# A change to a kernel

A Trainium2 kernel in raw Bass. Each change is traced through the code before it is run; then its result is given, and at the end why.

## The inputs

From the reference program:

~~~python
D_MODEL = 1024
BATCH = 1
SEQ = 512
DEPTH = 2
DEC_BATCH = 8
DEC_SEQ = 1
PAST_LEN = 2048
PAGE_SIZE = 128
EPS = 1e-6
N_SUB = 3
MACARON_W = 0.5
D_FF = 2816
HG_HEADS = 8
HG_KEY = 128
HG_VAL = 128
HG_WIDTH = HG_HEADS * HG_VAL
HG_CHUNK = 64
SSM_HEADS = 16
SSM_HEAD_DIM = 64
SSM_INNER = SSM_HEADS * SSM_HEAD_DIM
SSM_GROUPS = 4
SSM_STATE = 128
SSM_CONV = 4
SSM_CONV_CH = SSM_INNER + 2 * SSM_GROUPS * SSM_STATE
SSM_CHUNK = 64
AB_SIZES = (HG_HEADS * HG_KEY, HG_HEADS * HG_KEY, HG_WIDTH, HG_WIDTH, SSM_INNER, SSM_CONV_CH, SSM_HEADS)
AB_IN = sum(AB_SIZES)
AB_OUT = HG_WIDTH + SSM_INNER
MLA_HEADS = 16
MLA_Q_RANK = 512
MLA_KV_RANK = 256
MLA_NOPE = 128
MLA_ROPE = 64
MLA_V = 128
MLA_SCALE = (MLA_NOPE + MLA_ROPE) ** -0.5
ROPE_THETA = 10000.0
Q_BLOCK = 128
kernel_name = "hgrn2_ssd_mla_macaron_adaln_step"
F32 = jnp.float32
~~~

The reference program's inputs, by name, type and shape:

~~~text
x_prompt: float32 [1, 512, 1024]
x_sample: float32 [8, 1, 1024]
c_prompt: float32 [1, 1024]
c_sample: float32 [8, 1024]
state_hgrn: float32 [8, 8, 128, 128]
state_ssm: float32 [8, 16, 128, 64]
state_conv: float32 [8, 3, 2048]
cache_ckv: float32 [160, 128, 256]
cache_kpe: float32 [160, 128, 64]
page_table: int32 [8, 16]
ada_w: float32 [2, 1024, 9216]
ada_b: float32 [2, 9216]
norm_pre: float32 [2, 3, 1024]
norm_post: float32 [2, 3, 1024]
ffn_wg: float32 [2, 2, 1024, 2816]
ffn_wu: float32 [2, 2, 1024, 2816]
ffn_wd: float32 [2, 2, 2816, 1024]
w_in_ab: float32 [1024, 7184]
w_out_ab: float32 [2048, 1024]
hg_lb_logits: float32 [3, 1024]
hg_norm: float32 [1024]
ssm_conv_w: float32 [4, 2048]
ssm_conv_b: float32 [2048]
ssm_dt_bias: float32 [16]
ssm_a_log: float32 [16]
ssm_d: float32 [16]
ssm_norm: float32 [1024]
mla_w_dq: float32 [1024, 512]
mla_g_q: float32 [512]
mla_w_uq: float32 [512, 3072]
mla_w_dkv: float32 [1024, 320]
mla_g_kv: float32 [256]
mla_w_uk: float32 [256, 16, 128]
mla_w_uv: float32 [256, 16, 128]
mla_w_o: float32 [2048, 1024]
~~~

## The kernel

This version passes the check below. Parts that the changes do not touch are left out, as marked.

~~~python
from contextlib import ExitStack
import numpy as np
import concourse.bass as bass
from concourse import mybir
F32 = mybir.dt.float32
F32R = mybir.dt.float32r
BF16 = mybir.dt.bfloat16
I32 = mybir.dt.int32
ALU = mybir.AluOpType
ACT = mybir.ActivationFunctionType
AX_X = mybir.AxisListType.X
P = 128
D = 1024
DC = D // P
NP_ = 512
NB = 8
# ... lines 17 to 28 left out
HD = 64
MH = 16
RC = 2
ROPE = 64
PAGE = 128
NPAGE = 16
PAST = PAGE * NPAGE
QR_ = 32
QUARTERS = P // QR_
# ... lines 38 to 40 left out
PAGE_W = 4 * PAGE + 64
SCALE = float((128 + 64) ** -0.5)
NEG = -1e30
# ... lines 44 to 54 left out
def constants():
# ... lines 56 to 72 left out
    half = ROPE // 2
# ... lines 74 to 82 left out
    own = np.full((QR_, NB, NB), NEG)
# ... lines 84 to 120 left out
def build_program(nc, A, O):
    ctx = ExitStack()
    with ctx:
        def sb(name, shape, dt=F32):
# ... lines 125 to 131 left out
        def sem(name):
            return ctx.enter_context(nc.semaphore(name))
        PS = ctx.enter_context(nc.psum_tensor("PS", [P, 8, 512], F32))
# ... lines 135 to 140 left out
        Y, (HH,) = shared("sub_out", DC * T, [("hid_hi", [P, DC, T], F32R)])
        H, Y = (t[:, :].rearrange("p (a b) -> p a b", a=DC) for t in (H, Y))
# ... lines 143 to 147 left out
        W, (_, E0L, E1B, _, E1H) = shared(
            "weight_ring", 2 * WS * P,
            [("ring0", [P, 2 * DC * P], F32), ("early0_rest", [P, DC * P], BF16), ("early1_bf", [P, DC * P], BF16),
             ("ring1", [P, 2 * DC * P], F32), ("early1_hi", [P, DC * P], F32R)])
# ... lines 152 to 166 left out
        BIG, (GH_, GB, GL, MST), (_, OCH, OCB), (_, MIX_IN, _, GHB, GHL, GWL) = shared(
            "arena", 23600,
            [("gu_hi", [P, FC, T], F32R), ("gu_bf", [P, FC, T], BF16), ("gu_rest", [P, FC, T], BF16),
             ("mod_space", [P, 3 * P + 2 * DC * NSEQ], F32)],
            [("heads", [P, 2 * DC, T], F32), ("heads_hi", [P, 2 * DC, T], F32R), ("heads_bf", [P, 2 * DC, T], BF16)],
            [("hgrn_heads", [P, DC, T], F32), ("mixer_in", [P, DC, T], F32),
# ... lines 173 to 176 left out
        def const(name, rows=P):
# ... lines 178 to 182 left out
        class Arena:
            def __init__(self, t, start=0):
                self.t, self.at = t, start
            def take(self, *shape, rows=P):
                n = int(np.prod(shape))
                ap = self.t[0:rows, self.at:self.at + n]
                self.at += n
                assert self.at <= self.t.shape[1], self.at
                if len(shape) == 1:
                    return ap
                names = "abcd"[:len(shape)]
                return ap.rearrange(f"p ({' '.join(names)}) -> p {' '.join(names)}",
                                    **{k: v for k, v in zip(names, shape)})
        NORMED = Arena(BIG).take(DC, T)
        ar = Arena(MST)
# ... lines 198 to 200 left out
        ar = Arena(BIG)
        OC = ar.take(16, T)
# ... lines 203 to 223 left out
        yar = Arena(Y.rearrange("p a b -> p (a b)"))
# ... lines 225 to 231 left out
        ar = Arena(BIG, mix0)
# ... lines 233 to 267 left out
        assert ar.at <= HGRN_END
        SEG = EV[:, :, 0:NP_]
        yar = Arena(Y.rearrange("p a b -> p (a b)"))
        SM0 = yar.take(NB, GH, HD)
        CEX = yar.take(GH, NP_)
        SUU = CEX.rearrange("p a b -> p (a b)")[:, 0:2 * T].rearrange("p (a b) -> p a b", a=2)
        EAA = const("spare")[:, 0:16 * NB]
        ar = Arena(BIG, mix0)
        GQ = ar.take(4)
        GKV = ar.take(RC)
        CKV = ar.take(RC, T)
        KPE = ar.take(T)
        QL = ar.take(RC, MH, NB)
        QPS = ar.take(MH, NB, rows=ROPE)
        OL = ar.take(RC, MH, NB)
        CKVS = ar.take(RC, P, rows=NB)
        mla0 = ar.at
        CQ = Y[:, 0:4, :]
        CQH, CQB, CQL = HH[:, 4:8, :], GHB[:, 0:4, :], GHL[:, 0:4, :]
        QPE = H
        TMP = ar.take(T)
# ... lines 289 to 295 stand in the diff
        SMX = ar.take(2, 4)
        SNB = ar.take(2, 4)
        SRS = ar.take(2, 4)
# ... lines 299 to 302 left out
        def weights_of(qb):
            start = qb * (qb + 1) // 2 * P
            return PR[:, start:start + (qb + 1) * P]
        QLB = ar.take(RC, QR_)
        QPB = ar.take(2, QR_)
        PTD = ar.take(4, P)
        PTO = ar.take(QR_, rows=NB)
        DST = ar.take(10)
        ROW = ar.take(QR_ + P, rows=1)
        PD = ar.take(4, PAGE)
        PDO = ar.take(NB, rows=QR_)
        OP = ar.take(RC * P)
        WF = W[:, :, :].rearrange("p a b -> p (a b)")
        HEAD_W = 8 * P
        MLA_CONST = _COLS["neg"][1]
        war = Arena(WF, 2 * HEAD_W)
        yar = Arena(Y.rearrange("p a b -> p (a b)"))
# ... lines 320 to 329 stand in the diff
        const_in = sem("const_in")
        wait_passed = sem("wait_passed")
        w_arrived = [sem("w_arrived0"), sem("w_arrived1")]
# ... lines 333 to 439 left out
        m_cks = sem("m_cks")
        p_qc = sem("p_qc")
        p_perm = sem("p_perm")
# ... lines 443 to 452 stand in the diff
        p_pn = sem("p_pn")
        p_pt = sem("p_pt")
        p_ptc = sem("p_ptc")
        p_o = sem("p_o")
# ... lines 457 to 465 stand in the diff
        p_kv = sem("p_kv")
        p_kvc = sem("p_kvc")
        b_bc = sem("b_bc")
# ... lines 469 to 487 left out
        def pair(bank, cols=HT, rows=P):
# ... lines 489 to 491 left out
        def apart(eng):
            eng.sem_inc(wait_passed, 1)
# ... lines 494 to 497 left out
        GROUPS = {}
# ... lines 499 to 570 left out
        def _(sp):
            sp.dma_start(CT[:, :], A["const"]).then_inc(const_in, 16)
            sp.dma_start(X[:, :, :], A["x"]).then_inc(const_in, 16)
            sp.dma_start(CR, A["c"]).then_inc(const_in, 16)
            sp.dma_start(ADB[:, :, :], A["ada_b"]).then_inc(const_in, 16)
            sp.dma_start(NPRE[:, :, :], A["norm_pre"]).then_inc(const_in, 16)
            sp.dma_start(NPOST[:, :, :], A["norm_post"]).then_inc(const_in, 16)
            sp.dma_start(TABLE[:, :], A["page_table"]).then_inc(const_in, 16)
            def load(base, i, jj, tiles, src):
                slot = (base + jj) % 2
                sp.wait_ge(w_free, i * 2 + (base + jj + 1))
                sp.dma_start(W[:, slot, 0:tiles * P], src).then_inc(w_arrived[slot], 16)
# ... lines 583 to 587 left out
            def down(s, src, tiles, first):
# ... lines 589 to 591 left out
                def ada(i, jj):
                    if s < 5:
                        sp.wait_ge(mod_sums, i * 2 + ((s + 1) * 8 + jj + 1))
                        sp.dma_start(AD[:, :], A["ada_w"][i * 2 + ((s + 1) * 8 + jj)]).then_inc(ada_arrived, 16)
                if s == 1:
                    weights(0, 0)
                    weights(0, 1)
                    sp.wait_ge(part_done, ssm_group(SG_ - 1, 5) + 3)
# ... lines 600 to 612 left out
            for layer in range(2):
                ffn_up(layer * 3, layer * 2)
                down(layer * 3, A["ffn_wd"], FC, layer * 2 * DC)
                if layer == 0:
                    with sp.Fori(0, HG) as h:
                        for jj in range(2):
                            load(LOADS["hgrn"], h, jj, 16, A["w_hgrn"][h * 2 + jj])
                    with sp.Fori(0, SG_) as g:
                        for jj in range(2):
                            load(LOADS["ssm"], g, jj, 24, A["w_ssm"][g * 2 + jj])
                    down(1, A["w_out_ab"], 16, 0)
                else:
                    base = LOADS["latent"]
                    load(base, 0, 0, 16, A["mla_dq"][0])
                    load(base, 0, 1, 16, A["mla_dq"][1])
                    load(base, 0, 2, 24, A["mla_dkv"])
                    with sp.Fori(0, MH // 4) as i:
                        for jj in range(2):
                            load(LOADS["pairs"], i, jj, 24, A["mla_pairs"][i * 2 + jj])
                    base = LOADS["heads"]
                    sp.wait_ge(w_free, base + 2)
                    def head_weights(i, jj):
                        slot = (base + jj) % 2
                        sp.wait_ge(w_free, i * 2 + (base + jj + 1))
                        sp.dma_start(WF[:, slot * HEAD_W:(slot + 1) * HEAD_W],
# ... lines 638 to 647 stand in the diff
                        for jj in range(2):
                            pages_of(i, jj)
                            head_weights(i, jj + 2)
                    for jj in range(2):
                        pages_of(NB // 2 - 1, jj)
                    sp.wait_ge(k_free[0], NB // 2 + 1)
                    sp.wait_ge(w_free, LOADS["uv"] + 2)
# ... lines 655 to 660 stand in the diff
        @block.gpsimd
        def _(pool):
            pool.sem_inc(s_stored, 1)
            pool.sem_inc(st_ok, 1)
            pool.sem_inc(cv_ok, 1)
            pool.wait_ge(part_done, after_down(0))
            pool.wait_ge(acc_ready, 2)
            pool.dma_start(LB, A["lb_logits"]).then_inc(vec_in, 16)
            pool.dma_start(HVEC[:, 2, :], A["hg_norm"]).then_inc(vec_in, 16)
            pool.dma_start(CT2[:, :], A["mixer_const"]).then_inc(vec_in, 16)
            pool.dma_start(MSK[:, :, :], A["masks"]).then_inc(vec_in, 16)
            with pool.Fori(0, HG) as h:
                pool.wait_ge(h_done, h + 1)
                apart(pool)
                pool.dma_start(S0, A["state_hgrn"][h]).then_inc(s_loaded, 16)
                pool.wait_ge(h_s, h + 1)
                apart(pool)
                pool.dma_start(O["hgrn_prompt"][h], ST[:, NCH - 1, :]).then_inc(out_stored, 16)
                pool.wait_ge(s_new, h + 1)
                apart(pool)
                pool.dma_start(O["hgrn_sample"][h], S0).then_inc(out_stored, 16)
                pool.wait_ge(out_stored, h * 32 + 32)
                pool.sem_inc(s_stored, 1)
            pool.wait_ge(stage_done, 3 * HGRN_DONE)
            for dst, name in ((CW, "conv_w"), (DSK, "ssm_d"), (SNW, "ssm_norm"), (DTW, "w_dt"), (SMS[:, 0:2], "ssm_small")):
                pool.dma_start(dst, A[name]).then_inc(g_in, 16)
            pool.dma_start(STC, A["state_conv"][0]).then_inc(st_cin, 16)
            for g in range(SG_):
                pool.wait_ge(g_done, g + 1)
                pool.dma_start(SM0, A["state_ssm"][g]).then_inc(st_in, 16)
# ... lines 691 to 696 left out
                pool.sem_inc(cv_ok, 1)
                pool.wait_ge(g_conv, g * 4 + 4)
                if g + 1 < SG_:
                    pool.dma_start(STC, A["state_conv"][g + 1]).then_inc(st_cin, 16)
# ... lines 701 to 705 left out
                pool.sem_inc(st_ok, 1)
            pool.wait_ge(part_done, after_down(3))
            pool.wait_ge(acc_ready, 8)
            pool.dma_start(GQ, A["mla_gq"]).then_inc(m_cks, 16)
            pool.dma_start(GKV, A["mla_gkv"]).then_inc(m_cks, 16)
            pool.dma_start(CT2[:, MLA_CONST:], A["mixer_const"][:, MLA_CONST:]).then_inc(m_cks, 16)
            pool.wait_ge(m_norm, 4)
            pool.dma_start(O["ckv"], CKV).then_inc(out_stored, 16)
            pool.dma_start(O["kpe"], KPE[0:ROPE, :]).then_inc(out_stored, 16)
# ... lines 715 to 721 left out
        def _(pe):
            fence = fencer(pe)
            pe.sem_inc(w_free, 2)
# ... lines 725 to 937 left out
            def hgrn():
# ... lines 939 to 941 left out
                def head(h, more):
# ... lines 943 to 1033 left out
            def ssm():
# ... lines 1035 to 1039 left out
                product(0, [DTW[:, k, :] for k in range(DC)], rows_of(MIX_IN, DC), rows=16).then_inc(d_pe, 1)
# ... lines 1041 to 1053 left out
                def group_of_heads(g, more):
# ... lines 1055 to 1099 left out
                    for j in range(GH):
                        lo = (j % 2) * HD
# ... lines 1102 to 1128 left out
            def mla():
# ... lines 1130 to 1154 left out
                for c in range(3):
                    pe.wait_ge(m_copy, c + 2)
                    product(2 * (c + 1), tiles(slot, c * DC, DC), rows_of(H, DC)).then_inc(m_proj, 1)
                    if c == 0:
                        pe.wait_ge(m_copy, 4)
                        product(0, [ONES] * 4, rows_of(Y[:, 4:8, :], 4)).then_inc(m_ss, 1)
# ... lines 1161 to 1167 left out
                def queries(i, jj):
# ... lines 1169 to 1182 left out
                    for hh in range(2):
                        for r in range(RC):
                            last = pe.matmul(PS[:, 1, 3 * P + (hh * 2 + r) * NB:3 * P + (hh * 2 + r + 1) * NB],
                                             ukt[:, hh, r * P:(r + 1) * P], OC[:, i * 4 + (jj * 2 + hh), NP_:T],
                                             start=True, stop=True)
                    last.then_inc(p_ql, 1)
                def key_piece(n, hh):
                    if hh == 0:
                        w_ready(pe, LOADS["heads"], 0, n)
                    pe.wait_ge(p_kvc, 4 * n + 2 * hh)
                    for k in range(RC):
                        first = (LOADS["heads"] + n) % 2 * HEAD_W + (hh * 2 + k) * P
                        last = pe.matmul(PS[:, 4, :], WF[:, first:first + P], CKV[:, k, 0:NP_],
                                         start=(k == 0), stop=(k == RC - 1))
                    last.then_inc(p_kv, 1)
                def value_piece(n, half):
# ... lines 1199 to 1204 stand in the diff
                                             CKV[:, k, c * CH:(c + 1) * CH], uv[:, k, :],
                                             start=(k == 0), stop=(k == RC - 1))
                    last.then_inc(p_kv, 1)
# ... lines 1208 to 1221 stand in the diff
                        for qb in range(kb, 4):
                            last = pe.transpose(PS[:, kb, (qb - kb) * P:(qb - kb + 1) * P],
                                                weights_of(qb)[:, kb * P:(kb + 1) * P], IDENT)
                    last.then_inc(p_pt, 1)
                def mixed(n, hh):
                    pe.wait_ge(p_kvc, 4 * n + 4)
                    pe.wait_ge(p_ptc, n * 2 + hh + 1)
                    for kb in range(4):
                        last = pe.matmul(PS[:, 0, kb * P:NP_], VT[n % 2][:, kb, hh, :], keys_of(kb),
                                         start=(kb == 0), stop=(kb == 3))
# ... lines 1232 to 1242 stand in the diff
                                              start=(part == 0), stop=False)
                                else:
                                    half = part - RC
                                    pe.matmul(out[:, half * 64:half * 64 + 64], QPB[:, half, :],
                                              page[:, 4 * PAGE:4 * PAGE + 64], start=False, stop=(half == 1))
                    own = PS[0:QR_, 7, 256:256 + NB]
                    for r in range(RC):
                        pe.matmul(own, QLB[:, r, :], CKV[:, r, NP_:T], start=(r == 0), stop=False)
                    pe.matmul(own, QPB[0:ROPE, 0, :], KPE[0:ROPE, NP_:T], start=False, stop=True).then_inc(b_sc, 1)
# ... lines 1252 to 1270 stand in the diff
                    pe.wait_ge(b_row, n + 1)
                    pe.matmul(PS[:, 7, 392:393], ROW[:, QR_:QR_ + P], ONES[0:1, 0:1], start=True, stop=True)                        .then_inc(b_bc, 1)
                    pe.wait_ge(b_ex, n + 1)
                    for j in range(4):
                        pe.transpose(PS[:, 5, j * P:(j + 1) * P], PD[:, j, :], IDENT)
                    pe.transpose(PS[0:NB, 6, 0:QR_], PDO, IDENT[0:QR_, 0:QR_]).then_inc(b_pt, 1)
# ... lines 1277 to 1283 left out
                    if more:
                        key_piece(n + 1, 1)
# ... lines 1286 to 1291 left out
                    for r in range(RC):
# ... lines 1293 to 1295 left out
                with pe.Fori(0, MH // 4) as i:
                    for jj in range(2):
                        queries(i, jj)
# ... lines 1299 to 1304 stand in the diff
                last.then_inc(m_perm, 1)
                keep_busy(2, 10)
                for half in range(2):
                    key_piece(0, half)
                    value_piece(0, half)
# ... lines 1310 to 1314 left out
                for hh in range(8):
                    for k in range(RC):
                        last = pe.matmul(PS[:, 0, hh * NB:(hh + 1) * NB], W[:, slot, (k * 8 + hh) * P:(k * 8 + hh + 1) * P],
                                         OL[:, k, hh, :], start=(k == 0), stop=(k == RC - 1))
                last.then_inc(u_o, 1)
                pe.wait_ge(u_o, 1)
                pe.sem_inc(w_free, 1)
                slot = w_ready(pe, LOADS["uv"], 0, 1)
                for hh in range(8):
                    for k in range(RC):
                        last = pe.matmul(PS[:, 1, hh * NB:(hh + 1) * NB], W[:, slot, (k * 8 + hh) * P:(k * 8 + hh + 1) * P],
                                         OL[:, k, 8 + hh, :], start=(k == 0), stop=(k == RC - 1))
                last.then_inc(u_o, 1)
                pe.wait_ge(u_o, 2)
                pe.sem_inc(w_free, 1)
# ... lines 1330 to 1346 left out
        def _(act):
# ... lines 1348 to 1359 left out
            def pre_squares(n, hf, chunks):
                for c in chunks:
                    if n:
                        act.wait_ge(x_ready, piece(n - 1, hf, c))
                    act.activation(Y[:, c, side(hf)], X[:, c, side(hf)], ACT.Square).then_inc(pre_sq, 1)
# ... lines 1365 to 1370 left out
            def normed(n, hf, c):
                cols = prompt_half(hf)
# ... lines 1373 to 1382 left out
                if n == 1:
                    act.drain()
                    act.activation(GHB[:, c, side(hf)], dst[:, c, side(hf)], ACT.Copy).then_inc(bf_ready, 1)
            def cut_parts(src, hi, bf):
                act.activation(hi, src, ACT.Copy).then_inc(w_hi_ready, 1)
                act.activation(bf, src, ACT.Copy).then_inc(w_bf_ready, 1)
# ... lines 1389 to 1458 left out
            def down(s):
                stage, mixer = ("down", s), s % 3 == 1
                base, loads, _ = GROUPS[stage]
# ... lines 1462 to 1504 left out
                if mixer:
                    for c in range(2 * DC):
                        if c % DC == 0:
                            cut(0, 0, c // DC)
                        if c % 2:
                            act.activation(OCH[:, c, :], OC[:, c, :], ACT.Copy).then_inc(oc_hi, 1)
                        act.activation(OCB[:, c, :], OC[:, c, :], ACT.Copy).then_inc(oc_bf, 1)
# ... lines 1512 to 1526 left out
            def hgrn():
# ... lines 1528 to 1548 left out
                def head(h, more):
# ... lines 1550 to 1561 left out
                    act.activation(two(VF), pair(6), ACT.Copy).then_inc(h_vf, 1)
# ... lines 1563 to 1565 left out
                    act.activation(VV.rearrange("p a b -> p (a b)"), PS[:, 6, :], ACT.Copy).then_inc(h_v, 1)
# ... lines 1567 to 1575 left out
                    act.activation(KDT.rearrange("p a b -> p (a b)"), PS[:, 4, :], ACT.Copy).then_inc(h_kdt, 1)
# ... lines 1577 to 1593 left out
            def ssm():
# ... lines 1595 to 1609 left out
                act.sem_inc(g_r, 1)
                def raw(g, c, ahead=0):
                    act.wait_ge(part_done, ssm_group(g, c) + (6 * ahead + 3))
                    act.activation(two(XR[:, c, :]), pair(XBANK[c]), ACT.Copy).then_inc(g_raw, 1)
                act.wait_ge(cv_ok, 1)
                raw(0, 0)
                def group_of_heads(g, more):
# ... lines 1617 to 1627 left out
                    act.activation(BTK.rearrange("p a b -> p (a b)"), PS[:, 6, :], ACT.Copy).then_inc(g_btk, 1)
# ... lines 1629 to 1635 left out
                    for j in range(GH):
                        act.wait_ge(g_seg, g * 4 + (j + 1))
                        act.activation(SEG[:, j, :], SEG[:, j, :], ACT.Exp).then_inc(g_sege, 1)
                        if j == 1:
                            projected(g, 5)
                            act.activation(two(GZ[:, 1, :]), pair(ZBANK[1]), ACT.Copy).then_inc(g_zraw, 1)
# ... lines 1642 to 1661 left out
            def mla():
# ... lines 1663 to 1668 left out
                for c in range(4):
                    act.wait_ge(m_proj, c + 1)
                    if c % 2:
                        act.sem_inc(w_free, 1)
                    act.activation(two(CQ[:, c, :]), pair(2 * c), ACT.Copy)
                    act.activation(two(Y[:, 4 + c, :]), pair(2 * c), ACT.Square).then_inc(m_copy, 1)
# ... lines 1675 to 1687 left out
                def queries(i, jj, more):
                    n = i * 2 + jj
                    for c in range(3):
# ... lines 1691 to 1694 left out
                        act.activation(two(dst), pair(QBANK[c]), ACT.Copy).then_inc(p_qc, 1)
# ... lines 1696 to 1703 left out
                for c in range(4):
                    last = act.activation(CQB[:, c, :], CQ[:, c, :], ACT.Copy)
                last.then_inc(m_copy, 1)
                act.wait_ge(m_proj, 7)
                act.sem_inc(w_free, 1)
                act.activation(two(QR), pair(6), ACT.Copy).then_inc(m_copy, 1)
                act.wait_ge(m_ss, 2)
                inv_rms(m_root, RC * P)
# ... lines 1712 to 1714 left out
                        queries(i, jj, True)
                for jj in range(2):
                    queries(MH // 4 - 1, jj, jj == 0)
# ... lines 1718 to 1724 stand in the diff
                        act.sem_inc(w_free, 1)
                    act.activation(VT[jj % 2][:, 2 * half:2 * half + 2].rearrange("p a b c -> p (a b c)"), PS[:, 4, :],
                                   ACT.Copy).then_inc(p_kvc, 1)
                def exponentials(i, jj, hh):
                    for at, qb in enumerate((3, 2, 1, 0)):
                        act.wait_ge(p_mx, i * 16 + (jj * 8 + hh * 4 + at + 1))
                        act.activation(weights_of(qb), PS[:, qb, 0:(qb + 1) * P], ACT.Exp,
                                       bias=SNB[:, hh, qb:qb + 1], scale=SCALE,
                                       accum_out=SRS[:, hh, qb:qb + 1]).then_inc(p_pr, 1)
                def transposed(i, jj, hh):
                    act.wait_ge(p_pt, i * 4 + (jj * 2 + hh + 1))
                    for kb in range(4):
                        last = act.activation(keys_of(kb), PS[:, kb, 0:NP_ - kb * P], ACT.Copy)
                    last.then_inc(p_ptc, 1)
                def mixed(i, jj, hh):
                    act.wait_ge(p_o, i * 4 + (jj * 2 + hh + 1))
                    act.activation(OC[:, i * 4 + (jj * 2 + hh), 0:NP_], PS[:, 0, :], ACT.Copy).then_inc(p_oc, 1)
# ... lines 1742 to 1747 stand in the diff
                                   scale=SCALE, accum_out=DST[:, 4:5])
                    act.activation(PDO, PDO, ACT.Exp, bias=DST[0:QR_, 3:4], scale=SCALE,
                                   accum_out=DST[0:QR_, 5:6])
                    act.drain().then_inc(b_ex, 1)
                    if more:
                        key_piece(i, jj + 1, 0)
                    mixed(i, jj, 0)
                    act.wait_ge(b_pt, n + 1)
                    act.activation(PTD.rearrange("p a b -> p (a b)"), PS[:, 5, :], ACT.Copy)
                    act.activation(PTO, PS[0:NB, 6, 0:QR_], ACT.Copy).then_inc(b_ptc, 1)
                    act.wait_ge(b_all, n + 1)
                    act.activation(DST[:, 9:10], DST[:, 2:3], ACT.Exp, bias=DST[:, 8:9], scale=SCALE).then_inc(b_w, 1)
# ... lines 1760 to 1771 stand in the diff
                    key_piece(0, 0, half)
                    value_piece(0, 0, half)
                with act.Fori(0, MH // 4 - 1) as i:
# ... lines 1775 to 1780 left out
                for n in range(2):
                    act.activation(OC[:, 8 * n:8 * n + 8, NP_:T],
                                   PS[:, n, 0:8 * NB].rearrange("p (a b) -> p a b", a=8), ACT.Copy)
# ... lines 1784 to 1804 left out
        def _(dve):
            fence = fencer(dve)
            tt, ts, stt = dve.tensor_tensor, dve.tensor_scalar, dve.scalar_tensor_tensor
            dve.sem_inc(mod_sums, 1)
            dve.sem_inc(gu_taken, 2)
            dve.sem_inc(y_taken, 2)
            dve.sem_inc(part_done, 2)
            dve.sem_inc(p_oc, 2)
            dve.sem_inc(p_qc, 3)
            dve.sem_inc(p_qp, 1)
            dve.sem_inc(p_qlt, 1)
            dve.sem_inc(h_done, 1)
            dve.sem_inc(h_ptk, 2)
            def bcast(ap, axis, n):
                ap = ap.unsqueeze(axis)
                shape = list(ap.shape)
                shape[axis] = n
                return ap.to_broadcast(shape)
            def mod_copy(s, i, jj):
                dve.wait_ge(mod_sums, i * 2 + (s * 8 + jj + 2))
                if s == 0:
                    dve.sem_inc(w_free, 1)
# ... lines 1827 to 1845 left out
            def add_half(s, hf):
# ... lines 1847 to 1849 left out
                if hf:
                    dve.sem_inc(y_taken, 1)
            def cut_of(stage):
                base = LOADS[stage]
                def cut(i, jj, j):
# ... lines 1855 to 1858 left out
                    tt(WL_[:, buf, 0:n], W[:, slot, j * DC * P:j * DC * P + n], WH[:, buf, 0:n].bitcast(F32),
                       ALU.subtract).then_inc(w_rest_ready, 1)
                    if j == per_load(stage) - 1:
                        dve.drain()
                        dve.wait_ge(w_bf_ready, g + 1)
                        dve.sem_inc(w_free, 1)
# ... lines 1865 to 1875 left out
            def pre_norm(n, hf):
                ffn = n % 3 != 1
                dst = NORMED if ffn else MIX_IN if n == 1 else H
                cols, past = prompt_half(hf), slice(NP_, T)
# ... lines 1880 to 1895 left out
                def scaled(c):
# ... lines 1897 to 1899 left out
                    else:
                        tt(dst[:, c, cols], X[:, c, cols], R[:, cols], ALU.mult).then_inc(xr_ready, 1)
                scaled(0)
                scaled(1)
                for c in range(DC):
                    if n != 4:
                        dve.wait_ge(hid_ready, piece(n, hf, c))
                    if ffn:
                        stt(HL[:, c, cols], dst[:, c, cols], MOD[:, c, 0:1], HH[:, c, cols].bitcast(F32), ALU.add,
                            ALU.subtract).then_inc(rest_ready, 1)
# ... lines 1910 to 1916 left out
            def post_norm(s, hf):
                past = slice(NP_, T)
                cols = prompt_half(hf)
# ... lines 1920 to 1924 left out
                for c in range(0, DC, 2):
# ... lines 1926 to 1928 left out
                    for cc in range(c, c + 2):
                        tt(X[:, cc, side(hf)], X[:, cc, side(hf)], Y[:, cc, side(hf)], ALU.add).then_inc(x_ready, 1)
            def cut_rest(g, src, rest, hi):
                dve.wait_ge(w_hi_ready, g + 1)
                tt(rest, src, hi.bitcast(F32), ALU.subtract).then_inc(w_rest_ready, 1)
            def cut_pair(s, n):
# ... lines 1935 to 1943 left out
                dve.sem_inc(w_free, 1)
            def ffn_up(s, f):
                cut, cut_next = cut_of(("up", s)), cut_of(("down", s))
                def finish(i, jj):
# ... lines 1948 to 1955 left out
                    tt(GL[:, n, :], gu, GH_[:, n, :].bitcast(F32), ALU.subtract).then_inc(gu_ready, 1)
# ... lines 1957 to 1980 left out
            def down(s):
# ... lines 1982 to 1994 left out
                def tail():
# ... lines 1996 to 1998 left out
                    if groups == 3:
# ... lines 2000 to 2003 left out
                        dve.sem_inc(w_free, 1)
# ... lines 2005 to 2014 left out
                if s % 3 == 1:
                    for c in range(2 * DC):
# ... lines 2017 to 2023 left out
                        tt(OCL[:, c, :], OC[:, c, :], OCH[:, c, :].bitcast(F32), ALU.subtract).then_inc(oc_rest, 1)
# ... lines 2025 to 2034 left out
            def ssm_cut(g, c, ahead=0):
# ... lines 2036 to 2038 left out
                if c % 3 == 2:
                    dve.drain()
                    dve.wait_ge(w_bf_ready, ssm_group(g, c) + (6 * ahead + 1))
                    dve.sem_inc(w_free, 1)
            def hgrn_cut(h, c, ahead=0):
# ... lines 2044 to 2046 left out
                if c in (QUERY, GATE):
                    dve.drain()
                    dve.wait_ge(w_bf_ready, hgrn_group(h, c) + (4 * ahead + 1))
                    dve.sem_inc(w_free, 1)
            def hgrn():
# ... lines 2052 to 2066 left out
                tt(LB, LB, bcast(LMX, 1, 3), ALU.subtract).then_inc(lb_exp, 1)
# ... lines 2068 to 2093 left out
                def head(h, more):
# ... lines 2095 to 2097 left out
                    tt(KD.rearrange("p (a b) -> p a b", b=CH), B4[:, :, CH - 1:CH].to_broadcast([P, NCH, CH]), B4,
                       ALU.subtract).then_inc(h_d, 1)
                    for n, m in enumerate(LEVELS):
# ... lines 2101 to 2104 left out
                        tt(d[:, :, 0, :], ref, b[:, :, 0, :], ALU.subtract).then_inc(h_d, 1)
# ... lines 2106 to 2131 left out
                    for n in range(1 + len(LEVELS)):
# ... lines 2133 to 2142 left out
                        if n == 0:
                            tt(AB, src, bcast(const("fold")[:, 0:QR_], 1, NCH), ALU.mult).then_inc(h_ptk, 1)
# ... lines 2145 to 2181 left out
            def ssm():
# ... lines 2183 to 2214 left out
                dve.sem_inc(g_done, 1)
# ... lines 2216 to 2329 left out
            def mla():
# ... lines 2331 to 2344 left out
                def pair_of_heads(i, jj, more):
# ... lines 2346 to 2350 left out
                    rotate(QPE[:, n, :], 4).then_inc(p_qp, 1)
# ... lines 2352 to 2361 left out
                    dve.sem_inc(w_free, 1)
# ... lines 2363 to 2375 left out
                rotate(KPE, 4).then_inc(m_norm, 1)
# ... lines 2377 to 2385 left out
                def row_max(n, hh, qb):
                    dve.wait_ge(p_sc, n * 8 + (hh * 4 + 4 - qb))
# ... lines 2388 to 2392 left out
                    ts(SNB[:, hh, qb:qb + 1], SMX[:, hh, qb:qb + 1], -SCALE, None, ALU.mult).then_inc(p_mx, 1)
                def normalise(n, hh, qb):
                    p = weights_of(qb)
                    dve.wait_ge(p_pr, n * 8 + (hh * 4 + 4 - qb))
                    dve.reciprocal(SRI[:, hh, qb:qb + 1], SRS[:, hh, qb:qb + 1])
                    dve.drain()
                    ts(p, p, SRI[:, hh, qb:qb + 1], None, ALU.mult).then_inc(p_pn, 1)
# ... lines 2400 to 2405 left out
                def queries(b):
                    dve.tensor_copy(QLB[:, :, 0:MH], QL[:, :, :, b])
                    dve.tensor_copy(QPB[0:ROPE, 0, 0:MH], QPS[:, :, b])
                    dve.tensor_copy(QPB[ROPE:P, 1, 0:MH], QPS[:, :, b])
                    dve.drain().then_inc(b_q, 1)
                def own_max(b):
                    dve.wait_ge(b_sc, b + 1)
                    tt(PDO, PS[0:QR_, 7, 256:256 + NB], const("own", QR_)[:, bass.ds(b * NB, NB)], ALU.add)
                    dve.reduce_max(DST[:, 0:1], PS[:, 6, :], AX_X)
                    dve.drain()
                    dve.reduce_max(DST[0:QR_, 1:2], PDO, AX_X)
# ... lines 2417 to 2421 left out
                def common_max(b):
                    dve.wait_ge(b_mt, b + 1)
                    dve.reduce_max(ROW[:, 0:QR_], PS[0:1, 7, 264:264 + P].rearrange("p (a b) -> p b a", a=QUARTERS), AX_X)
                    dve.drain()
                    ts(ROW[:, QR_:QR_ + P].rearrange("p (a b) -> p a b", a=QUARTERS),
# ... lines 2427 to 2438 stand in the diff
                    tt(DST[:, 7:8], DST[:, 7:8], DST[:, 9:10], ALU.mult)
                    dve.drain()
                    dve.wait_ge(b_o, b + 1)
# ... lines 2442 to 2459 stand in the diff
                for jj in range(2):
                    step(MH // 4 - 1, jj, jj == 0)
                fence()
# ... lines 2463 to 2558 left out
def kernel(**inputs):
# ... lines 2560 to 2564 left out
    A = {n: nc.dram_tensor(f"in_{n}", a.shape, _mybir.dt.from_np(a.dtype), kind="ExternalInput").ap()
# ... lines 2566 to 2573 left out
    def rows(a):
# ... lines 2575 to 2584 left out
~~~

## The check

Each version is built for the chip and then run in the instruction-level simulator with its race detector on. The run must end, and the outputs must be finite and agree with the reference within bounds. A version can fail by a data race, a semaphore race, a deadlock, NaN or inf, wrong values, a read of memory that it has not written, or a refusal by the build. The simulator fills memory that was never written with NaN and refuses most reads of bytes that still belong to an earlier tile.

## Change 1, to the kernel above

~~~diff
--- before.py
+++ after.py
@@ -289,7 +289,7 @@
         QR = ar.take(T)
         SQL = ar.take(2, T)
         ar = Arena(BIG, mla0)
-        KN = ar.take(2, NP_)
+        KNB, KNL = (ar.take(NP_).bitcast(BF16).rearrange("p (a b) -> p a b", a=2) for _ in range(2))
         VT = [ar.take(NCH, 2, P) for _ in range(2)]
         PR = ar.take(10 * P)
         PTR = ar.take(10 * P)
@@ -320,10 +320,16 @@
         aar = Arena(AD)
         car = Arena(PARTS)
         mar = Arena(PARTS, _WIDTH[1])
-        PAGES = [[yar.take(PAGE_W) for _ in range(7)] + [war.take(PAGE_W) for _ in range(7)]
-                 + [ar.take(PAGE_W) for _ in range(2)],
-                 [aar.take(PAGE_W) for _ in range(5)] + [car.take(PAGE_W) for _ in range(6)] + [mar.take(PAGE_W)]
-                 + [ar.take(PAGE_W) for _ in range(4)]]
+        EARLY_PAGES = [[war.take(PAGE_W) for _ in range(7)] + [ar.take(PAGE_W)],
+                       [car.take(PAGE_W) for _ in range(6)] + [mar.take(PAGE_W), ar.take(PAGE_W)]]
+        LATE_PAGES = [aar.take(PAGE_W) for _ in range(5)] + [ar.take(PAGE_W) for _ in range(3)]
+        def page_at(jj, quarter, q):
+            return (EARLY_PAGES[jj] if quarter < 2 else LATE_PAGES)[2 * q + quarter % 2]
+        har = Arena(HH.rearrange("p a b -> p (a b)"))
+        KNH, QNH, QPH, KPH = har.take(2, NP_), har.take(NP_), har.take(NP_), har.take(NP_)
+        yar = Arena(Y.rearrange("p a b -> p (a b)"), har.at)
+        QNB, QNL, KPS2 = (yar.take(NP_ // 2).bitcast(BF16) for _ in range(3))
+        QPS2 = yar.take(NP_).bitcast(BF16).rearrange("p (a b) -> p a b", a=2)
         assert car.at <= MLA_CONST
         TABLE = sb("page_table", [1, NB * NPAGE], I32)
         stage_done = sem("stage_done")
@@ -443,10 +449,6 @@
         p_qp = sem("p_qp")
         p_ql = sem("p_ql")
         p_qlt = sem("p_qlt")
-        p_v = sem("p_v")
-        p_vc = sem("p_vc")
-        p_k = sem("p_k")
-        p_kc = sem("p_kc")
         p_sc = sem("p_sc")
         p_mx = sem("p_mx")
         p_pr = sem("p_pr")
@@ -457,9 +459,15 @@
         p_oc = sem("p_oc")
         k_in = [sem("k_in0"), sem("k_in1")]
         k_free = [sem("k_free0"), sem("k_free1")]
+        k_late_in = sem("k_late_in")
+        k_late_free = sem("k_late_free")
+        key_hi = sem("key_hi")
+        key_rest_done = sem("key_rest_done")
+        rope_key_hi = sem("rope_key_hi")
+        query_hi = sem("query_hi")
+        query_rest_done = sem("query_rest_done")
         b_q = sem("b_q")
         b_sc = sem("b_sc")
-        b_mx = sem("b_mx")
         b_ex = sem("b_ex")
         b_m = sem("b_m")
         b_mt = sem("b_mt")
@@ -638,10 +646,15 @@
                                      A["mla_pairs"][i * 2 + jj][:, 12 * P:20 * P]).then_inc(w_arrived[slot], 16)
                     def pages_of(i, jj):
                         sp.wait_ge(k_free[jj], i + 1)
-                        for pg in range(NPAGE):
-                            page = sp.value_load(TABLE[0:1, bass.ds(i * (2 * NPAGE) + (jj * NPAGE + pg), 1)],
-                                                 min_val=0, max_val=A["pages"].shape[0] - 1)
-                            sp.dma_start(PAGES[jj][pg], A["pages"][page]).then_inc(k_in[jj], 16)
+                        for quarter in range(4):
+                            if quarter == 2:
+                                sp.wait_ge(k_late_free, i * 2 + (jj + 1))
+                            for q in range(QUARTERS):
+                                pg = 4 * q + quarter
+                                page = sp.value_load(TABLE[0:1, bass.ds(i * (2 * NPAGE) + (jj * NPAGE + pg), 1)],
+                                                     min_val=0, max_val=A["pages"].shape[0] - 1)
+                                sp.dma_start(page_at(jj, quarter, q), A["pages"][page])\
+                                  .then_inc(k_in[jj] if quarter < 2 else k_late_in, 16)
                     head_weights(0, 0)
                     head_weights(0, 1)
                     with sp.Fori(0, NB // 2 - 1) as i:
@@ -655,6 +668,7 @@
                     load(LOADS["uv"], 0, 0, 16, A["mla_uv"][0])
                     load(LOADS["uv"], 0, 1, 16, A["mla_uv"][1])
                     sp.wait_ge(k_free[1], NB // 2 + 1)
+                    sp.wait_ge(k_late_free, NB + 1)
                     down(4, A["mla_wo"], 16, 0)
                 ffn_up(layer * 3 + 2, layer * 2 + 1)
                 down(layer * 3 + 2, A["ffn_wd"], FC, (layer * 2 + 1) * DC)
@@ -1199,6 +1213,7 @@
                     slot = (LOADS["heads"] + n) % 2
                     uv = WF[:, slot * HEAD_W + 4 * P:(slot + 1) * HEAD_W].rearrange("p (a b) -> p a b", a=2)
                     pe.wait_ge(p_kvc, 4 * n + 2 * half + 1)
+                    pe.wait_ge(key_rest_done, 2 * n + half + 1)
                     for c in (2 * half, 2 * half + 1):
                         for k in range(RC):
                             last = pe.matmul(PS[:, 4, (c % 2) * 256:(c % 2 + 1) * 256],
@@ -1208,14 +1223,19 @@
                 def scores(n, hh):
                     lo = hh * ROPE
                     pe.wait_ge(p_kvc, 4 * n + 2 * hh + 1)
+                    pe.wait_ge(key_rest_done, 2 * n + hh + 1)
+                    pe.wait_ge(query_hi, 3 * n + hh + 2)
+                    pe.wait_ge(query_rest_done, 3 * n + hh + 2)
                     for qb in (3, 2, 1, 0):
                         if qb == 0:
                             pe.wait_ge(p_oc, n * 2 + hh + 2)
-                        pe.matmul(PS[:, qb, 0:(qb + 1) * P], OC[:, 2 * n + hh, qb * P:(qb + 1) * P],
-                                  KN[:, hh, 0:(qb + 1) * P], start=True, stop=False)
-                    for qb in (3, 2, 1, 0):
-                        pe.matmul(PS[:, qb, 0:(qb + 1) * P], QPE[lo:lo + ROPE, n, qb * P:(qb + 1) * P],
-                                  KPE[lo:lo + ROPE, 0:(qb + 1) * P], start=False, stop=True).then_inc(p_sc, 1)
+                        rows, cols = slice(qb * P, (qb + 1) * P), slice(0, (qb + 1) * P)
+                        out = PS[:, qb, cols]
+                        pe.matmul(out, QNH[:, rows], KNH[:, hh, cols], start=True, stop=False)
+                        pe.matmul(out, QPH[lo:lo + ROPE, rows], KPH[lo:lo + ROPE, cols], start=False, stop=False)
+                        pe.matmul(out, QNB[:, rows], KNL[:, hh, cols], start=False, stop=False)
+                        pe.matmul(out, QNL[:, rows], KNB[:, hh, cols], start=False, stop=False)
+                        pe.matmul(out, QPS2[:, hh, rows], KPS2[:, cols], start=False, stop=True).then_inc(p_sc, 1)
                 def transposes(n, hh):
                     pe.wait_ge(p_pn, n * 8 + hh * 4 + 4)
                     for kb in range(4):
@@ -1232,11 +1252,13 @@
                     last.then_inc(p_o, 1)
                 def page_scores(i, jj):
                     pe.wait_ge(b_q, i * 2 + (jj + 1))
-                    pe.wait_ge(k_in[jj], i * (16 * NPAGE) + 16 * NPAGE)
+                    pe.wait_ge(k_in[jj], i * (8 * NPAGE) + 8 * NPAGE)
                     for quarter in range(4):
+                        if quarter == 2:
+                            pe.wait_ge(k_late_in, (i * 2 + (jj + 1)) * (8 * NPAGE))
                         for part in range(4):
                             for q in range(QUARTERS):
-                                page = PAGES[jj][4 * q + quarter]
+                                page = page_at(jj, quarter, q)
                                 out = PS[q * QR_:(q + 1) * QR_, 6, quarter * PAGE:(quarter + 1) * PAGE]
                                 if part < RC:
                                     pe.matmul(out, QLB[:, part, :], page[:, part * PAGE:(part + 1) * PAGE],
@@ -1252,19 +1274,21 @@
                 def page_mix(i, jj):
                     pe.wait_ge(b_ptc, i * 2 + (jj + 1))
                     pe.wait_ge(b_all, i * 2 + (jj + 1))
-                    for j in range(4):
+                    for j in (2, 3, 0, 1):
                         for q in range(QUARTERS):
-                            pe.matmul(PS[q * QR_:(q + 1) * QR_, 7, 0:RC * P], PTD[:, j, q * QR_:(q + 1) * QR_],
-                                      PAGES[jj][4 * q + j][:, 2 * PAGE:4 * PAGE], start=(j == 0),
-                                      stop=(j == 3 and q > 0))
+                            last = pe.matmul(PS[q * QR_:(q + 1) * QR_, 7, 0:RC * P], PTD[:, j, q * QR_:(q + 1) * QR_],
+                                             page_at(jj, j, q)[:, 2 * PAGE:4 * PAGE], start=(j == 2),
+                                             stop=(j == 1 and q > 0))
+                        if j == 3:
+                            last.then_inc(k_late_free, 1)
                     pe.matmul(PS[0:QR_, 7, 0:RC * P], PTO, CKVS.rearrange("p a b -> p (a b)"),
                               start=False, stop=True).then_inc(b_o, 1)
                 def step(n, more):
                     scores(n, 0)
                     page_scores(n // 2, n % 2)
+                    if more:
+                        key_piece(n + 1, 0)
                     transposes(n, 0)
-                    if more:
-                        key_piece(n + 1, 0)
                     pe.wait_ge(b_m, n + 1)
                     pe.matmul(PS[0:1, 7, 264:264 + P], DST[:, 2:3], IDENT, start=True, stop=True).then_inc(b_mt, 1)
                     mixed(n, 0)
@@ -1299,6 +1323,7 @@
                 fence()
                 for bb in range(2):
                     pe.sem_inc(k_free[bb], 1)
+                pe.sem_inc(k_late_free, 1)
                 keep_busy(2, 8)
                 for r in range(RC):
                     last = pe.transpose(PS[0:NB, 5, r * P:(r + 1) * P], CKV[:, r, NP_:T], IDENT)
@@ -1718,7 +1743,17 @@
                 fence()
                 def key_piece(i, jj, hh):
                     act.wait_ge(p_kv, i * 8 + (4 * jj + 2 * hh + 1))
-                    act.activation(KN[:, hh, :], PS[:, 4, :], ACT.Copy).then_inc(p_kvc, 1)
+                    act.activation(KNH[:, hh, :], PS[:, 4, :], ACT.Copy).then_inc(key_hi, 1)
+                    act.activation(KNB[:, hh, :], PS[:, 4, :], ACT.Copy).then_inc(p_kvc, 1)
+                def query_parts(i, head):
+                    q = OC[:, i * 4 + head, 0:NP_]
+                    act.activation(QNB, q, ACT.Copy)
+                    act.activation(QNH, q, ACT.Copy).then_inc(query_hi, 1)
+                def rope_parts(i, jj):
+                    q = QPE[:, i * 2 + jj, 0:NP_]
+                    for hh in range(2):
+                        act.activation(QPS2[0:ROPE, hh, :], q[hh * ROPE:(hh + 1) * ROPE, :], ACT.Copy)
+                    act.activation(QPH, q, ACT.Copy).then_inc(query_hi, 1)
                 def value_piece(i, jj, half):
                     act.wait_ge(p_kv, i * 8 + (4 * jj + 2 * half + 2))
                     if half:
@@ -1742,6 +1777,7 @@
                 def step(i, jj, more):
                     n = i * 2 + jj
                     exponentials(i, jj, 0)
+                    query_parts(i, 2 * jj + 1)
                     transposed(i, jj, 0)
                     act.wait_ge(b_m, n + 1)
                     act.activation(PD.rearrange("p a b -> p (a b)"), PS[:, 6, :], ACT.Exp, bias=DST[:, 3:4],
@@ -1760,12 +1796,18 @@
                     exponentials(i, jj, 1)
                     if more:
                         value_piece(i, jj + 1, 0)
+                        query_parts(i, 2 * jj + 2)
                     transposed(i, jj, 1)
                     if more:
                         key_piece(i, jj + 1, 1)
+                        rope_parts(i, jj + 1)
                     mixed(i, jj, 1)
                     if more:
                         value_piece(i, jj + 1, 1)
+                act.activation(KPS2[ROPE:P, :], KPE[ROPE:P, 0:NP_], ACT.Copy)
+                act.activation(KPH, KPE[:, 0:NP_], ACT.Copy).then_inc(rope_key_hi, 1)
+                query_parts(0, 0)
+                rope_parts(0, 0)
                 act.wait_ge(m_perm, 2)
                 act.activation(CKVS.rearrange("p a b -> p (a b)"), PS[0:NB, 5, 0:RC * P], ACT.Copy)
                 for half in range(2):
@@ -2427,12 +2469,25 @@
                        bcast(ROW[:, 0:QR_], 1, QUARTERS), -SCALE, None, ALU.mult).then_inc(b_row, 1)
                     dve.wait_ge(b_bc, b + 1)
                     dve.tensor_copy(DST[:, 8:9], PS[:, 7, 392:393]).then_inc(b_all, 1)
-                def combine(b, jj):
+                def key_rest(i, jj, hh):
+                    dve.wait_ge(key_hi, i * 4 + (2 * jj + hh + 1))
+                    tt(KNL[:, hh, :], PS[:, 4, :], KNH[:, hh, :].bitcast(F32), ALU.subtract).then_inc(key_rest_done, 1)
+                def query_rest(i, jj, hh):
+                    dve.wait_ge(query_hi, i * 6 + (3 * jj + 2 * hh + 1))
+                    tt(QNL, OC[:, i * 4 + (2 * jj + hh), 0:NP_], QNH.bitcast(F32), ALU.subtract).then_inc(query_rest_done, 1)
+                def rope_rest(i, jj):
+                    dve.wait_ge(query_hi, i * 6 + (3 * jj + 2))
+                    for hh in range(2):
+                        own = slice(hh * ROPE, (hh + 1) * ROPE)
+                        last = tt(QPS2[ROPE:P, hh, :], QPE[own, i * 2 + jj, 0:NP_], QPH[own, :].bitcast(F32), ALU.subtract)
+                    last.then_inc(query_rest_done, 1)
+                def page_sum(b):
                     dve.wait_ge(b_ex, b + 1)
                     tt(DST[:, 6:7], DST[:, 4:5], DST[:, 5:6], ALU.add)
                     dve.drain()
                     dve.wait_ge(b_w, b + 1)
                     tt(DST[:, 6:7], DST[:, 6:7], DST[:, 9:10], ALU.mult).then_inc(b_sum, 1)
+                def combine(b, jj):
                     dve.wait_ge(b_tot, b + 1)
                     dve.reciprocal(DST[:, 7:8], PS[:, 7, 393:394])
                     dve.drain()
@@ -2442,18 +2497,35 @@
                     dve.sem_inc(k_free[jj], 1)
                     ts(OP, PS[:, 7, 0:RC * P], DST[:, 7:8], None, ALU.mult)
                     dve.drain().then_inc(b_on, 1)
+                def page_out(b):
                     dve.wait_ge(b_oc, b + 1)
                     dve.tensor_copy(OL[:, :, :, b], PS[:, 7, 432:432 + RC * MH].rearrange("p (a b) -> p a b", a=RC))
                 def step(i, jj, more):
                     n = i * 2 + jj
                     softmax(n, 0)
                     own_max(n)
+                    query_rest(i, jj, 1)
                     common_max(n)
+                    if more:
+                        key_rest(i, jj + 1, 0)
                     softmax(n, 1)
+                    page_sum(n)
+                    if more:
+                        query_rest(i, jj + 1, 0)
+                        key_rest(i, jj + 1, 1)
                     combine(n, jj)
+                    if more:
+                        rope_rest(i, jj + 1)
+                    page_out(n)
                     if more:
                         queries(n + 1)
                 queries(0)
+                dve.wait_ge(rope_key_hi, 1)
+                tt(KPS2[0:ROPE, :], KPE[0:ROPE, 0:NP_], KPH[0:ROPE, :].bitcast(F32), ALU.subtract)
+                query_rest(0, 0, 0)
+                rope_rest(0, 0)
+                for hh in range(2):
+                    key_rest(0, 0, hh)
                 with dve.Fori(0, MH // 4 - 1) as i:
                     for jj in range(2):
                         step(i, jj, True)
~~~

### Trace

1. Diff, in order.
- KN becomes two bf16 tiles, KNB and KNL.
- PAGES splits into EARLY_PAGES per parity and one shared LATE_PAGES. New operands lie in HH/Y.
- Unused semaphores go; key, query and late-page semaphores arrive.
- SP loads pages by quarter, with `k_late_free` before quarter 2, and a new final wait.
- PE: `value_piece` and `scores` gain waits; scores use five products. `page_mix` runs j = 2, 3, 0, 1; `key_piece(n + 1, 0)` moves before the transposes.
- ACT: KNH/KNB from bank 4, `query_parts`, `rope_parts`.
- DVE: `key_rest`, `query_rest`, `rope_rest`; `combine` splits into `page_sum`, `combine`, `page_out`.

2. Space. Each `ar.take(NP_)` is 512 fp32 words, or 1024 bf16 = 2 x 512, so KNB plus KNL equal the old KN (1024 words). Pages from `ar` fall from six to five. T = 512 + 8 = 520, so HH holds 4160 words. KNH, QNH, QPH and KPH take 1024 + 3 x 512 = 2560; three tiles of 256 and QPS2 of 512 bring the end to 3840. Y shares HH's bytes, but the second arena starts at `har.at`, so no two overlap. `HH.rearrange` depends on what `shared` returns, which is left out.

3. Page indices. `2 * q + quarter % 2` covers 0 to 7; EARLY has 7 + 1 and 6 + 1 + 1, LATE has 5 + 3. SP and PE both use `page_at` with `pg = 4 * q + quarter`, so the mapping is unchanged.

4. Can `k_in` or `k_late_in` pass early? Eight pages give 128 = `8 * NPAGE`. Late pages for n+1 are issued only at `k_late_free` n+2, after `page_mix(n)` has finished its j = 3 products, and PE passed `k_late_in` 128(n+1) before that. So no later DMA can fill an earlier count. The start increment and the eight matmul increments are all PE's: 1 + 8 = 9 = `NB + 1`, which SP awaits before AD can be reloaded.

5. Does SP block a load PE needs? SP runs pages 0, head weights 2, early pages 1, then `k_late_free >= 2`, meaning `page_mix(0)`. Step 0 needs only weights 1 (`head_weights(0, 1)`, issued up front). Generally late pages n wait for `page_mix(n-1)`, whose step uses weights n, issued after pages n-2. Middle n = 3: `page_mix(2)` needs weights 3, behind pages 1. No cycle.

6. Accumulation. `start=(j == 2)` is now the first j, and j = 1 closes quadrants 1 to 3, with the PTO product closing quadrant 0. In scores only the first product has start and only the fifth has stop. QPS2 rows 0:64 hold bf16 q, rows 64:128 its rest; KPS2 rows 0:64 hold the key rest and 64:128 bf16 key, so the product is both cross terms.

7. Query counts. ACT increments `query_hi` in the order head 0, rope, head 1: 3n+1, 3n+2, 3n+3. DVE follows that order in `query_rest_done`. Scores wait for 3n+2 and 3n+3. Wrap case jj = 1: rope waits `6i + 8` = 3(2i+2)+2, and OC index `i * 4 + 4` is the next pair. At n = 7 `more` is False.

8. Can new query parts overwrite operands in use? `query_parts(i, 2 * jj + 1)` follows `exponentials(i, jj, 0)`, whose last `p_mx` wait derives from the fourth `p_sc`, so scores(n,0) is complete; those scores waited for `query_rest_done`, so DVE's reading of QNH is over too. The next head and rope parts follow `exponentials(i, jj, 1)` likewise. `mixed` overwrites OC's query only after its scores, hence after the residual. KNH slot 0 is rewritten after slot-0 scores, and slot 1 after `transposed(i, jj, 1)`.

9. First use of HH/Y bytes. ACT writes KPS2 after its `fence()`; PE and DVE also call fences. How `fencer` joins them is left out. The former page DMAs into Y hung on PE increments after the printed PE fence.

10. Deadlock on DVE? `key_rest(n+1, 0)` follows `common_max`; ACT's matching key piece follows `b_ex` and needs `p_kv`, which PE issued before its transposes. PE's wait in that piece is `p_kvc` 4n+4, from the preceding step. Then `key_rest(n+1, 1)` precedes `combine`. PE's second key piece may lie behind a wait on `b_sum`, but `page_sum` now comes first and supplies it. `rope_rest` needs 3n+5, from ACT after that key piece. `value_piece` waits 2n+3 and 2n+4 of `key_rest_done`, both issued by then. Prologue: ACT makes rope key, head 0, rope, then keys; DVE consumes them in that order, and neither waits on a value made later. PE lines 1277-1283 and 1286-1291 are left out.

11. Bank 4. ACT runs `KNH ... .then_inc(key_hi, 1)` and then `KNB` from the same `PS[:, 4, :]`. DVE's `key_rest` waits only for `key_hi` and also reads `PS[:, 4, :]`. In the prologue DVE is already at `key_rest(0, 0, 0)`, so ACT's second read and DVE's read can overlap. The Trainium skill's PSUM page says two engines reading one bank and quadrant together raise a collision on the chip. Is a write unordered too? No: PE's next write, `value_piece`, waits for both `p_kvc` and `key_rest_done`. So this is read against read, with no byte changed between them; whether the simulator's race detector counts it is not settled by the code.

12. Legality. `rope_rest` reads QPE and QPH on the same partitions, so its two SBUF inputs share a quadrant; only the output is shifted by 64. `key_rest` has one PSUM input and one SBUF input. GpSimd touches none of it. F32R and bf16 products into one fp32 bank are ordinary operands.

13. Weighing. Counts, slots, reuse and splits all close. The riskiest new access is the DVE read of bank 4 beside ACT's KNB read; the rewrite of that bank is closed by `pe.wait_ge(key_rest_done, 2 * n + half + 1)`. A detector that judges accesses involving a write should accept it, while one modelling read collisions would report a bank conflict. A pass is the likelier forecast, with that conflict the chief alternative.

Verdict before the run: it passes the check (chance of passing: 66 in 100).

### Result

The version failed with a data race.

~~~text
PsumBankConflict: PSUM bank conflict (core 0): DVE READ(PS) and the earlier Activation READ(PS) both use PSUM bank 4, partitions 0-31, and nothing orders them: the earlier instruction is Activation instruction #1366 and engine DVE is only synchronized with Activation instructions through #1365.
Prior Instruction I-16135 : ACT Activation out=[dt.bfloat16@arena_set+21564:[[47200, 128], [1, 512]]] in=[dt.float32@PS_set+2048:[[4096, 128], [1, 512]], 0, 1, 0] func=ActivationFunctionType.Copy  update:S[p_kvc]++1
Current Instruction I-19638 : DVE TensorTensor wait:S[key_hi]>=1 out=[dt.bfloat16@arena_set+22588:[[47200, 128], [1, 512]]] in=[dt.float32@PS_set+2048:[[4096, 128], [1, 512]], dt.float32@hid_hi_set:[[4160, 128], [1, 512]]] op=AluOpType.subtract  update:S[key_rest_done]++1
~~~

## Trying a fix

Step 11 names this overlap: the earlier Activation read is KNB's, #1366 updating `p_kvc`; DVE's subtract waits `key_hi` >= 1, synchronized only through KNH's #1365. DVE must wait for the second read's count, `p_kvc` 4n + 2hh + 1, leaving `key_hi` redundant.

~~~diff
--- before.py
+++ after.py
@@ -462,5 +462,4 @@
         k_late_in = sem("k_late_in")
         k_late_free = sem("k_late_free")
-        key_hi = sem("key_hi")
         key_rest_done = sem("key_rest_done")
         rope_key_hi = sem("rope_key_hi")
@@ -1744,5 +1743,5 @@
                 def key_piece(i, jj, hh):
                     act.wait_ge(p_kv, i * 8 + (4 * jj + 2 * hh + 1))
-                    act.activation(KNH[:, hh, :], PS[:, 4, :], ACT.Copy).then_inc(key_hi, 1)
+                    act.activation(KNH[:, hh, :], PS[:, 4, :], ACT.Copy)
                     act.activation(KNB[:, hh, :], PS[:, 4, :], ACT.Copy).then_inc(p_kvc, 1)
                 def query_parts(i, head):
@@ -2471,5 +2470,5 @@
                     dve.tensor_copy(DST[:, 8:9], PS[:, 7, 392:393]).then_inc(b_all, 1)
                 def key_rest(i, jj, hh):
-                    dve.wait_ge(key_hi, i * 4 + (2 * jj + hh + 1))
+                    dve.wait_ge(p_kvc, i * 8 + (4 * jj + 2 * hh + 1))
                     tt(KNL[:, hh, :], PS[:, 4, :], KNH[:, hh, :].bitcast(F32), ALU.subtract).then_inc(key_rest_done, 1)
                 def query_rest(i, jj, hh):
~~~

ACT raises `p_kvc` four times a head, so the wait gives 1 and 3 in the prologue and 4n + 2hh + 1 later. It covers both bank 4 reads and the KNH write. The next `p_kvc` needs a value piece, which PE holds for `key_rest_done`; no cycle appears, since KNB follows KNH directly. The remaining risk is a later fault in the same large change, such as bounds or an order in left-out lines. Chance of passing: 80 in 100.

The patched version passed the check.

The run confirms that DVE's wait on `p_kvc` closes the bank 4 overlap and that no other fault was reported; the patched version was not run on a chip. The patch cures the fault and gives up only the overlap of DVE's subtract with ACT's KNB copy. The printed code shows no second such place. The forecast's "four times a head" is false: `p_kvc` rises four times per n, which is a pair of heads.

## Why change 1 failed

The rule comes from the message and from the Trainium skill's PSUM page: two engines may not touch one bank and quadrant at once, reads against reads included. Before the change, ACT's single KN copy was the only read of a key piece in bank 4, and PE's next write there waited for the `p_kvc` that this copy raised.

On a chip: the overlap does harm whenever the reads coincide. The page measures ScalarE-read with VectorE-read raising `PSUM_COLLISION` and returning mostly wrong data.

The trace in hindsight. Step 11 found the exact pair and cited the page that decides it, then set it aside: "this is read against read, with no byte changed between them". The page includes reads against reads, and the result reports this bank conflict as a data race.

Step 13 repeated the error by making the conflict only the alternative: "A detector that judges accesses involving a write should accept it" let unknown checker behaviour outweigh a stated hardware rule.

Step 9 rightly left ACT's first writes to the HH and Y bytes open, because `fencer` is not printed, so step 13's "Counts, slots, reuse and splits all close" claimed more than the trace had shown. The patched version passed, so those writes raised no report. Step 12's shift of 64 holds only for `hh = 0`: for `hh = 1` the inputs and the output of `rope_rest` are all on rows 64 to 127. The counts recomputed in steps 2, 4 and 7 hold: 3840 words, 9 increments, and `6i + 8`.

To carry over. When a change gives a second engine an access to a PSUM bank and quadrant, check that semaphores order it wholly before or wholly after each access of the other engine there; reads against reads count as a conflict.
